# First RMS norm: the rstd scaling moves from a Vector pass into the transposing matmul through a per-block diagonal, with the squares in their own scratch

A Trainium2 kernel in raw Bass, reviewed for correctness before it was run.

## The reference

~~~python
import math
import jax, jax.numpy as jnp
from jax import lax
import numpy as np
D_MODEL = 1024
BATCH = 1
SEQ = 512
DEPTH = 1
N_META = 16
BLOCK = 128
WINDOW = 128
PAD_FRONT = BLOCK - N_META
ATTN_HEADS = 8
ATTN_KV_HEADS = 2
HEAD_DIM = 64
ROPE_THETA = 10000.0
ATTN_Q_W = ATTN_HEADS * HEAD_DIM
ATTN_KV_W = ATTN_KV_HEADS * HEAD_DIM
GLA_HEADS = 4
GLA_KEY_DIM = 64
GLA_VAL_DIM = 128
GLA_K_W = GLA_HEADS * GLA_KEY_DIM
GLA_V_W = GLA_HEADS * GLA_VAL_DIM
GLA_GATE_RANK = 16
GLA_GATE_NORM = 16.0
GLA_CHUNK = 64
N_GROUPS = 4
EXPERTS_PER_GROUP = 8
EXPERT_TOP_K = 2
EXPERT_FF = 256
NORM_EPS = 1e-6
MASK_VALUE = -1e30
IN_WIDTHS = (ATTN_Q_W, ATTN_KV_W, ATTN_KV_W,
             GLA_K_W, GLA_K_W, GLA_V_W, GLA_V_W,
             GLA_GATE_RANK,
             D_MODEL, D_MODEL)
IN_TOTAL = sum(IN_WIDTHS)
kernel_name = "hybrid_swa_sink_gla_hmoe_meta"
def rms_norm(x, w):
    xf = x.astype(jnp.float32)
    y = xf * lax.rsqrt(jnp.mean(xf * xf, axis=-1, keepdims=True) + NORM_EPS)
    return (y * w.astype(jnp.float32)).astype(x.dtype)
def rope(x, pos):
    half = HEAD_DIM // 2
    inv_freq = ROPE_THETA ** (-(jnp.arange(half, dtype=jnp.float32) * 2.0) / HEAD_DIM)
    ang = pos.astype(jnp.float32)[:, None] * inv_freq[None, :]
    cos = jnp.cos(ang)[None, :, None, :]
    sin = jnp.sin(ang)[None, :, None, :]
    xf = x.astype(jnp.float32)
    x1, x2 = xf[..., :half], xf[..., half:]
    return jnp.concatenate([x1 * cos - x2 * sin, x2 * cos + x1 * sin], axis=-1).astype(x.dtype)
def swa_with_sinks(q, k, v, sinks):
    B, T = q.shape[0], q.shape[1]
    nb = T // BLOCK
    G = ATTN_HEADS // ATTN_KV_HEADS
    qb = q.reshape(B, nb, BLOCK, ATTN_KV_HEADS, G, HEAD_DIM)
    kb = k.reshape(B, nb, BLOCK, ATTN_KV_HEADS, HEAD_DIM)
    vb = v.reshape(B, nb, BLOCK, ATTN_KV_HEADS, HEAD_DIM)
    pad5 = ((0, 0), (1, 0), (0, 0), (0, 0), (0, 0))
    k_band = jnp.concatenate([jnp.pad(kb, pad5)[:, :-1], kb], axis=2)
    v_band = jnp.concatenate([jnp.pad(vb, pad5)[:, :-1], vb], axis=2)
    k_meta = k[:, PAD_FRONT:BLOCK]
    v_meta = v[:, PAD_FRONT:BLOCK]
    scale = 1.0 / math.sqrt(HEAD_DIM)
    s_band = jnp.einsum('bnqhgd,bnkhd->bnhgqk', qb, k_band).astype(jnp.float32) * scale
    s_meta = jnp.einsum('bnqhgd,bmhd->bnhgqm', qb, k_meta).astype(jnp.float32) * scale
    q_idx = jnp.arange(nb)[:, None] * BLOCK + jnp.arange(BLOCK)[None, :]
    k_idx = (jnp.arange(nb)[:, None] - 1) * BLOCK + jnp.arange(2 * BLOCK)[None, :]
    dq = q_idx[:, :, None] - k_idx[:, None, :]
    band_ok = (dq >= 0) & (dq < WINDOW) & (k_idx[:, None, :] >= BLOCK)
    meta_idx = PAD_FRONT + jnp.arange(N_META)
    meta_ok = meta_idx[None, None, :] <= q_idx[:, :, None]
    s_band = jnp.where(band_ok[None, :, None, None], s_band, MASK_VALUE)
    s_meta = jnp.where(meta_ok[None, :, None, None], s_meta, MASK_VALUE)
    sink = jnp.broadcast_to(sinks.astype(jnp.float32).reshape(1, 1, ATTN_KV_HEADS, G, 1, 1),
                            s_meta.shape[:-1] + (1,))
    p = jax.nn.softmax(jnp.concatenate([s_meta, s_band, sink], axis=-1), axis=-1)
    p_meta = p[..., :N_META].astype(v.dtype)
    p_band = p[..., N_META:N_META + 2 * BLOCK].astype(v.dtype)
    o = (jnp.einsum('bnhgqk,bnkhd->bnqhgd', p_band, v_band)
         + jnp.einsum('bnhgqm,bmhd->bnqhgd', p_meta, v_meta))
    return o.reshape(B, T, ATTN_Q_W)
def gla_chunked(q, k, v, gk):
    B, T, H, DK = q.shape
    DV = v.shape[-1]
    n = T // GLA_CHUNK
    def chunks(a):
        return a.astype(jnp.float32).reshape(B, n, GLA_CHUNK, H, a.shape[-1]).transpose(0, 3, 1, 2, 4)
    qc = chunks(q) * (DK ** -0.5)
    kc, vc, gc = chunks(k), chunks(v), chunks(gk)
    b = jnp.cumsum(gc, axis=-2)
    b_mid = b[..., GLA_CHUNK // 2:GLA_CHUNK // 2 + 1, :]
    b_last = b[..., -1:, :]
    att = jnp.einsum('bhnid,bhnjd->bhnij', qc * jnp.exp(b - b_mid), kc * jnp.exp(b_mid - b))
    causal = jnp.tril(jnp.ones((GLA_CHUNK, GLA_CHUNK), dtype=bool))
    att = jnp.where(causal, att, 0.0)
    o_intra = jnp.einsum('bhnij,bhnjv->bhniv', att, vc)
    chunk_kv = jnp.einsum('bhnjd,bhnjv->nbhdv', kc * jnp.exp(b_last - b), vc)
    chunk_decay = jnp.exp(b_last[..., 0, :]).transpose(2, 0, 1, 3)
    def step(state, inp):
        kv, dec = inp
        return dec[..., None] * state + kv, state
    _, states = lax.scan(step, jnp.zeros((B, H, DK, DV), jnp.float32), (chunk_kv, chunk_decay))
    o_inter = jnp.einsum('bhnid,nbhdv->bhniv', qc * jnp.exp(b), states)
    o = (o_intra + o_inter).transpose(0, 2, 3, 1, 4).reshape(B, T, H, DV)
    return o.astype(v.dtype)
def hier_moe(xn, router_group, router_expert, w_gate, w_up, w_down):
    xf = xn.astype(jnp.float32)
    g_logits = xf @ router_group.astype(jnp.float32)
    g_prob = jax.nn.softmax(g_logits, axis=-1)
    g_idx = jnp.argmax(g_logits, axis=-1)
    g_w = jnp.take_along_axis(g_prob, g_idx[:, None], axis=-1)
    e_logits_all = jnp.einsum('nd,gde->nge', xf, router_expert.astype(jnp.float32))
    e_logits = jnp.take_along_axis(e_logits_all, g_idx[:, None, None], axis=1)[:, 0]
    top_v, top_i = lax.top_k(e_logits, EXPERT_TOP_K)
    top_p = jax.nn.softmax(top_v, axis=-1) * g_w
    e_w = jnp.sum(jax.nn.one_hot(top_i, EXPERTS_PER_GROUP, dtype=jnp.float32) * top_p[..., None], axis=1)
    combine = (jax.nn.one_hot(g_idx, N_GROUPS, dtype=jnp.float32)[:, :, None] * e_w[:, None, :]).astype(xn.dtype)
    y = jnp.zeros_like(xn)
    for g in range(N_GROUPS):
        hg = jax.nn.silu(jnp.einsum('nd,edf->nef', xn, w_gate[g])) * jnp.einsum('nd,edf->nef', xn, w_up[g])
        y = y + jnp.einsum('nef,efd->nd', hg * combine[:, g, :, None], w_down[g])
    return y
def hybrid_layer(h, valid, pos, norm1_w, w_in, q_norm_w, k_norm_w, attn_sinks, gla_gate_up,
                 gla_gate_bias, gla_norm_w, w_attn_branch, w_gla_branch, w_out, norm2_w,
                 router_group, router_expert, expert_w_gate, expert_w_up, expert_w_down):
    B, T, D = h.shape
    xn = rms_norm(h, norm1_w)
    proj = xn @ w_in
    parts = []
    off = 0
    for w in IN_WIDTHS:
        parts.append(proj[..., off:off + w])
        off += w
    qa, ka, va, qg, kg, vg, rg, gdown, gate_a, gate_g = parts
    qa = rope(rms_norm(qa.reshape(B, T, ATTN_HEADS, HEAD_DIM), q_norm_w), pos)
    ka = rope(rms_norm(ka.reshape(B, T, ATTN_KV_HEADS, HEAD_DIM), k_norm_w), pos)
    va = va.reshape(B, T, ATTN_KV_HEADS, HEAD_DIM)
    y_attn = swa_with_sinks(qa, ka, va, attn_sinks) @ w_attn_branch
    gk = jax.nn.log_sigmoid((gdown @ gla_gate_up + gla_gate_bias).astype(jnp.float32)) / GLA_GATE_NORM
    gk = gk.reshape(B, T, GLA_HEADS, GLA_KEY_DIM)
    kg = kg.reshape(B, T, GLA_HEADS, GLA_KEY_DIM) * valid[None, :, None, None]
    og = gla_chunked(qg.reshape(B, T, GLA_HEADS, GLA_KEY_DIM), kg,
                     vg.reshape(B, T, GLA_HEADS, GLA_VAL_DIM), gk)
    og = rms_norm(og, gla_norm_w) * jax.nn.silu(rg.reshape(B, T, GLA_HEADS, GLA_VAL_DIM))
    y_gla = og.reshape(B, T, GLA_V_W) @ w_gla_branch
    merged = jax.nn.sigmoid(gate_a) * y_attn + jax.nn.sigmoid(gate_g) * y_gla
    h = h + (merged @ w_out) * valid[None, :, None]
    xn2 = rms_norm(h, norm2_w).reshape(B * T, D)
    y_ffn = hier_moe(xn2, router_group, router_expert, expert_w_gate, expert_w_up, expert_w_down)
    return h + y_ffn.reshape(B, T, D) * valid[None, :, None]
def setup_inputs(seed: int = 0) -> dict:
    key = jax.random.key(seed)
    ks = jax.random.split(key, 20)
    f32 = jnp.float32
    def nrm(k, shape, scale):
        return jax.random.normal(k, shape, f32) * scale
    L = DEPTH
    E = EXPERTS_PER_GROUP
    return {
        "x": nrm(ks[0], (BATCH, SEQ, D_MODEL), 1.0),
        "meta_tokens": nrm(ks[1], (N_META, D_MODEL), 1.0),
        "norm1_w": 1.0 + nrm(ks[2], (L, D_MODEL), 0.02),
        "w_in": nrm(ks[3], (L, D_MODEL, IN_TOTAL), D_MODEL ** -0.5),
        "q_norm_w": 1.0 + nrm(ks[4], (L, HEAD_DIM), 0.02),
        "k_norm_w": 1.0 + nrm(ks[5], (L, HEAD_DIM), 0.02),
        "attn_sinks": nrm(ks[6], (L, ATTN_HEADS), 0.5),
        "gla_gate_up": nrm(ks[7], (L, GLA_GATE_RANK, GLA_K_W), GLA_GATE_RANK ** -0.5),
        "gla_gate_bias": nrm(ks[8], (L, GLA_K_W), 0.02),
        "gla_norm_w": 1.0 + nrm(ks[9], (L, GLA_VAL_DIM), 0.02),
        "w_attn_branch": nrm(ks[10], (L, ATTN_Q_W, D_MODEL), ATTN_Q_W ** -0.5),
        "w_gla_branch": nrm(ks[11], (L, GLA_V_W, D_MODEL), GLA_V_W ** -0.5),
        "w_out": nrm(ks[12], (L, D_MODEL, D_MODEL), D_MODEL ** -0.5),
        "norm2_w": 1.0 + nrm(ks[13], (L, D_MODEL), 0.02),
        "router_group": nrm(ks[14], (L, D_MODEL, N_GROUPS), D_MODEL ** -0.5),
        "router_expert": nrm(ks[15], (L, N_GROUPS, D_MODEL, E), D_MODEL ** -0.5),
        "expert_w_gate": nrm(ks[16], (L, N_GROUPS, E, D_MODEL, EXPERT_FF), D_MODEL ** -0.5),
        "expert_w_up": nrm(ks[17], (L, N_GROUPS, E, D_MODEL, EXPERT_FF), D_MODEL ** -0.5),
        "expert_w_down": nrm(ks[18], (L, N_GROUPS, E, EXPERT_FF, D_MODEL), EXPERT_FF ** -0.5),
    }
def reference(x, meta_tokens, norm1_w, w_in, q_norm_w, k_norm_w, attn_sinks, gla_gate_up,
              gla_gate_bias, gla_norm_w, w_attn_branch, w_gla_branch, w_out, norm2_w,
              router_group, router_expert, expert_w_gate, expert_w_up, expert_w_down):
    B, S, D = x.shape
    meta = jnp.broadcast_to(meta_tokens.astype(x.dtype)[None], (B, N_META, D))
    h = jnp.concatenate([jnp.zeros((B, PAD_FRONT, D), x.dtype), meta, x], axis=1)
    T = h.shape[1]
    idx = jnp.arange(T)
    valid = (idx >= PAD_FRONT).astype(x.dtype)
    pos = idx - PAD_FRONT
    for l in range(DEPTH):
        h = hybrid_layer(h, valid, pos, norm1_w[l], w_in[l], q_norm_w[l], k_norm_w[l],
                         attn_sinks[l], gla_gate_up[l], gla_gate_bias[l], gla_norm_w[l],
                         w_attn_branch[l], w_gla_branch[l], w_out[l], norm2_w[l],
                         router_group[l], router_expert[l], expert_w_gate[l],
                         expert_w_up[l], expert_w_down[l])
    return h[:, BLOCK:]
_drawn_inputs = setup_inputs
def setup_inputs(seed=0):
    import zlib
    import numpy as np
    out = dict(_drawn_inputs(seed))
    spreads = {}
    factors = {'q_norm_w': 8.0,
     'k_norm_w': 7.59,
     'attn_sinks': 8.0,
     'gla_gate_bias': 7.129,
     'gla_norm_w': 3.216,
     'norm2_w': 2.89}
    for name, (base, spread) in spreads.items():
        noise = np.random.default_rng([zlib.crc32(name.encode()), seed]).standard_normal(out[name].shape)
        drawn = base * np.exp(spread * noise) if base else spread * noise
        out[name] = __import__('jax').numpy.asarray(drawn.astype(out[name].dtype))
    for name, factor in factors.items():
        out[name] = (out[name] * factor).astype(out[name].dtype)
    return out
~~~

## The kernel before

This version passed the check below.

Parts that the change does not touch are left out, as marked.

~~~python
from contextlib import ExitStack
import numpy as np
import concourse.bass as bass
from concourse import mybir
F32 = mybir.dt.float32
F32R = mybir.dt.float32r
BF16 = mybir.dt.bfloat16
U32 = mybir.dt.uint32
I32 = mybir.dt.int32
ALU = mybir.AluOpType
ACT = mybir.ActivationFunctionType
AX = mybir.AxisListType
D = 1024
T = 512
P = 128
NB = T // P
KT = D // P
NM = 16
XC = NM + T
HQ, HKV, DH = 8, 2, 64
GH, GK, GV = 4, 64, 128
GC = 64
NCH = T // GC
RANK = 16
NG, EPG, FF = 4, 8, 256
NE = NG * EPG
EPS = 1e-6
SCALE = DH ** -0.5
NEG = -1e30
CW = 256
SLOT = 64
PAIRS = NE // 2
BODIES = PAIRS // 2
PART = 32
PARTS = (0, 2, 3, 5)
PACK = PART + NM
GU_BANK = (0, 1)
H_BANK = (2, 3)
DOWN_BANKS = ((4, 5), (6, 7))
ROWS_BANKS = (0, 1, 2, 3)
W_BANKS = (4, 7)
OH_BANK = (5, 6)
SCATTER_BANKS = (4, 7, 5, 6)
LAST_BANKS = (0, 1, 2, 3, 4, 5, 6, 7)
PICK_BANKS = (1, 2, 3, 5)
FIRST_FLIP_BANK = 6
TOTAL_BANK = 0
QA, KA, QG, KG, VG, RG, GD, GA, GG = 0, 512, 768, 1024, 1280, 1792, 2304, 2320, 3344
LOGITS = 2 * NG + NE
WO = 22
KW = P + NM
CST = {}
# ... lines 53 to 57 left out
NCST = _o
def shape_tables():
# ... lines 60 to 79 left out
    put("slots", np.tile(np.arange(1, SLOT + 1, dtype=np.float32), (P, 1)))
# ... lines 81 to 84 left out
    put("tok", np.concatenate([np.tile(np.arange(NB, dtype=np.float32) * P - 2 * T, (P, 1)), i.astype(np.float32)], 1))
# ... lines 86 to 125 left out
CHUNKS = weight_chunks()
NCHUNK = len(CHUNKS)
EARLY_DMAS = 2
CONST_DMAS = 18
# ... lines 130 to 195 left out
SCHEDULE = schedule()
RG_ORDER = [step[1:] for step in SCHEDULE if step[0] == "unit" and CHUNKS[step[1]][0] == "rg"]
def layer_kernel(nc, x, meta_tokens, norm1_w, w_in, q_norm_w, k_norm_w, attn_sinks, gla_gate_up, gla_gate_bias,
                 gla_norm_w, w_attn_branch, w_gla_branch, w_out, norm2_w, router_rows, norm2_rows,
                 expert_w_gate, expert_w_up, expert_w_down, table, triangle, rows_hbm, out):
    with ExitStack() as ctx:
        def sb(name, shape, dt=F32):
            return ctx.enter_context(nc.sbuf_tensor(name, shape, dt))
        def sem(name):
            return ctx.enter_context(nc.semaphore(name))
# ... lines 206 to 237 left out
        G = 82 * K1
# ... lines 239 to 263 left out
        Q = G + 64 * K1 + 256
# ... lines 265 to 267 left out
        Y = Q + 8 * K1
# ... lines 269 to 290 left out
        tabm = more("tabm", [NM, 2, DH])
        kvm = more("kvm", [P, CW])
        km, vm = kvm[0:NM, 0:P], kvm[:, P:2 * P]
        kT = more("kT", [P, NB, KW])
        zm = more("zm", [P, 2, NM])
        lm = more("lm", [P, 2, NM])
        bm = more("bm", [P, 2, NM])
        kgm = at("kgm", 81 * K1, [NM, CW])
        dec = more("dec", [P, 2 * NCH])
        att_stat = more("att_stat", [P, 2, 5, HQ])
        xpm = at("xpm", G + 52 * K1, [P, KT, PACK], F32R)
        gdp = at("gdp", G + 40 * K1, [P, KT, PACK], F32R)
        gd_hi, gd_lo, xm_hi, xm_lo = (t[:, :, a:a + NM] for t in (gdp, xpm) for a in (0, PART))
        norm1_b = at("norm1_b", G + 24 * K1, [P, D])
        norm1_1 = at("norm1_1", G + 28 * K1, [1, D])
        gdT = at("gdT", G + 64 * K1 + 256 + 4 * K1 + 512, [RANK + 1, XC])
        g_l = g_q1
        xj = at("xj", G + 32 * K1, [NM, D])
        reset = at("reset", Y + 16 * K1, [P, T])
        xnT = [at(f"xnT{i}", 4 * i * K1, [P, KT, P]) for i in range(2)]
        xs = [at(f"xs{i}", (8 + 4 * i) * K1, [P, D]) for i in range(2)]
        WE = arena_size - 96 * K1
        place = [80 * K1]
        logits = more("logits", [P, NB, LOGITS])
        group_max = more("group_max", [P, NB, 8])
        group = more("group", [P, NB, 4, NG])
        in_group = more("in_group", [P, NB, NE])
        best = more("best", [P, NB, 8])
        second = more("second", [P, NB, NE])
        e_tmp = more("e_tmp", [P, NB, NE])
        b1 = more("b1", [P, NB, 12])
        chosen = more("chosen", [P, NB, NE], F32R)
        rank = more("rank", [P, NB, NE])
        n_round = more("n_round", [P, 12])
        rounds_i = more("rounds_i", [P, 1], I32)
        info = more("info", [P, NB, PAIRS, 8], BF16)
        row_no = more("row_no", [P, PAIRS], U32)
# ... lines 328 to 351 left out
        tiles = [ctx.enter_context(nc.psum_tensor(f"bank{i}", [P, 512], F32)) for i in range(8)]
# ... lines 353 to 356 left out
        s_early = sem("table_loaded")
        s_const = sem("constants_loaded")
        s_w = [sem(f"weights{i}_loaded") for i in range(2)]
        s_hi = sem("weights_hi")
        s_lo = sem("weights_lo")
        s_half_hi = sem("first_columns_hi")
        s_half_lo = sem("first_columns_lo")
        s_part = sem("first_parts_copied")
        s_ones = sem("ones_set")
        s_out = sem("out_stored")
        s_set = sem("constants_set")
        s_set2 = sem("gate_rows_set")
        s_reset = sem("chunk_starts_set")
        s_vm0 = sem("meta_values_cleared")
        s_pm = sem("meta_probs_kept")
        s_sumsq = sem("x_squares_summed")
        s_mean = sem("x_means")
        s_rstd = sem("x_rstd")
        s_xr = sem("x_scaled")
        s_xhi = sem("xT_hi")
        s_xlo = sem("meta_xT_lo")
        s_l = sem("log_terms")
        s_diff = sem("decay_differences")
        s_exp = sem("decay_exps")
        s_gla_in = sem("gla_inputs")
        s_square = sem("norm_squares")
        s_mean2 = sem("norm_means")
        s_norm = sem("norm_rstd")
        s_krope = sem("k_roped")
        s_qrope = sem("q_roped")
        s_re = sem("rg_exp")
        s_ogn = sem("gla_out_normed")
        s_max = sem("score_max")
        s_prob = sem("probs_ready")
        s_es = sem("sink_terms")
        s_pv = sem("pv_done")
        s_ohi = sem("oT_hi")
# ... lines 394 to 505 left out
        def _(pe):
# ... lines 507 to 546 left out
            def first_outputs():
# ... lines 548 to 552 left out
                for ks in (range(KT - 1), (KT - 1,)):
# ... lines 554 to 558 left out
                    for i, (ps, wh, wl) in enumerate(pair):
                        for k in ks:
                            pe.wait_ge(s_mlo, k + 1)
                            last = nc.tensor.matmul(ps[:, 0:CW], mlo[:, 0, k, :], wh[:, k, :], start=False, stop=(k == KT - 1))
                        if ks[-1] == KT - 1:
                            last.then_inc(banks.done(("unit", WO + i, 0)), 1)
            pe.wait_ge(s_early, EARLY_DMAS * 16)
            pe.wait_ge(s_ones, 3)
            for step in SCHEDULE:
                kind = step[0]
                if kind == "xin":
                    for half in range(2):
                        ps = banks.take(pe, "unit", ("norm1", half))
                        nc.tensor.matmul(ps[:, :], ones[0:1, :].bitcast(F32), norm1_1[:, half * 512:(half + 1) * 512],
                                         start=True, stop=True).then_inc(banks.done(("norm1", half)), 1)
                elif kind == "xT":
                    for b in range(NB):
                        pe.wait_ge(s_xr, b + 1)
                        for half in range(2):
                            ps = banks.take(pe, "x", ("xT", b, half))
                            for k in range(4):
                                src = xr[:, b, :].rearrange("p (c k) -> p k c", k=KT)[:, 4 * half + k, :]
                                last = nc.tensor.transpose(ps[:, k * P:(k + 1) * P], src, ident)
                            last.then_inc(banks.done(("xT", b, half)), 1)
                elif kind == "xm" and step[1] == 1:
                    pe.wait_ge(s_xr, NB + 1)
                    ps = banks.take(pe, "T", "xmT")
                    for k in range(KT):
                        src = xm[:, :].rearrange("p (c k) -> p k c", k=KT)[:, k, :]
                        last = nc.tensor.transpose(ps[:, k * NM:(k + 1) * NM], src, ident[0:NM, 0:NM])
                    last.then_inc(banks.done("xmT"), 1)
                elif kind == "unit":
                    _, c, u = step
                    name, c0, n, kt = CHUNKS[c]
                    if c in (WO, WO + 1) and u == 0:
                        if c == WO:
                            first_outputs()
                        continue
                    if c in (0, 1) and u == 0:
                        if c == 0:
                            first_units()
# ... lines 600 to 635 left out
                elif kind == "gates":
                    j = step[1]
                    pe.wait_ge(s_const, (CONST_DMAS - EARLY_DMAS) * 16)
                    pe.wait_ge(*banks.emptied(("unit", 0, 0)))
                    ps = banks.take(pe, "unit", ("z", j))
                    nc.tensor.matmul(ps[:, :], gate_up[:, j * P:(j + 1) * P], gdT[:, NM:XC],
                                     start=True, stop=True).then_inc(banks.done(("z", j)), 1)
                    if j == 0:
                        continue
# ... lines 645 to 712 left out
                elif kind == "kT":
# ... lines 714 to 718 left out
                    ps = banks.take(pe, "T", "kTm")
                    nc.tensor.transpose(ps[:, 0:NM], krm[:, :], ident[0:NM, 0:NM]).then_inc(banks.done("kTm"), 1)
                elif kind == "qT":
                    b = step[1]
# ... lines 723 to 727 left out
                elif kind == "S":
# ... lines 729 to 734 left out
                    for j in range(2):
# ... lines 736 to 738 left out
                        k = kT[j * DH:(j + 1) * DH, :, :].rearrange("p b c -> p (b c)")[:, first:first + width]
                        nc.tensor.matmul(ps[:, 0:width], q, k, start=True, stop=True).then_inc(banks.done(("S", b, i, j)), 1)
                elif kind == "PT":
                    _, b, i = step
                    n0 = 2 * (4 * b + i)
                    for j in range(2):
# ... lines 745 to 748 left out
                        if b > 0:
                            nc.tensor.transpose(ps[:, 0:128], p[:, 0:128], ident)
                        nc.tensor.transpose(ps[:, 128:256], p[:, own:own + P], ident).then_inc(banks.done(("PT", b, i, j)), 1)
                elif kind == "metaT":
                    b = step[1]
                    pe.wait_ge(s_pm, 8 * (b + 1))
                    ps = banks.take(pe, "T", step)
                    nc.tensor.transpose(ps[:, 0:P], pm[b % 2][:, :, :], ident).then_inc(banks.done(step), 1)
                elif kind == "vmeta":
                    pe.wait_ge(*banks.emptied(("unit", 5, "m")))
                    ps = banks.take(pe, "T", step)
                    nc.tensor.matmul(ps[:, 0:P], C("copies", NM), vm[0:NM, :], start=True, stop=True).then_inc(banks.done(step), 1)
                elif kind == "PV":
                    _, b, i = step
# ... lines 763 to 811 left out
                elif kind == "rank":
# ... lines 813 to 821 left out
                    nc.tensor.matmul(rank_ps[:, b * NE:(b + 1) * NE], tri_r[:, :], chosen[:, b, :],
                                     start=(b == 0), stop=True).then_inc(s_ranked, 1)
                    if b == NB - 1:
                        pe.wait_ge(banks.free[TOTAL_BANK], banks.uses[TOTAL_BANK])
# ... lines 826 to 999 left out
        def _(sp):
# ... lines 1001 to 1006 left out
            for b in range(NB):
                sp.dma_start(h[:, b, :], x[0, b * P:(b + 1) * P, :]).then_inc(s_x[b], 16)
            for c in range(2):
                load_w(c)
            sp.dma_start(xm[:, :], meta_tokens).then_inc(s_meta, 16)
            for dst, src in consts[EARLY_DMAS:]:
                sp.dma_start(dst, src).then_inc(s_const, 16)
            for c in range(2, NCHUNK):
                load_w(c)
            def load(pair, s, gate_up, slots=(0, 1)):
                for j in slots:
                    e = pair * 2 + j
                    for i, w in ((0, expert_w_gate), (1, expert_w_up)) if gate_up else ((2, expert_w_down),):
                        src = w[0].rearrange("g e a n -> (g e) a n")[bass.ds(e, 1), :, :]
                        src = src.rearrange("o (p k) n -> p (o k) n", p=P) if gate_up else \
                            src.rearrange("o (k p) n -> p (o k) n", p=P)
                        sp.dma_start(we[s][j][i][:, :, :], src).then_inc((s_wgu if gate_up else s_wd)[s], 16)
            def reload(i, n):
                for s in range(2):
# ... lines 1026 to 1059 left out
        def _(act):
            link = chain(act, s_act)
            for dst, src in consts[:EARLY_DMAS]:
                act.dma_start(dst, src).then_inc(s_early, 16)
            norms = [0]
            def squares(src, rows, width):
                if norms[0]:
                    act.wait_ge(s_mean2, norms[0])
                norms[0] += 1
                nc.scalar.activation(n_sq[0:rows, 0:width], src, ACT.Square).then_inc(s_square, 1)
            def scaled_rows(b):
                if b >= 2:
                    act.wait_ge(s_xsd[b - 2], 16)
                act.wait_ge(s_r2, b + 1)
                nc.scalar.activation(xs[b % 2][:, :].rearrange("p (k c) -> p c k", k=KT),
                                     h[:, b, :].rearrange("p (c k) -> p c k", k=KT), ACT.Copy,
                                     scale=b1[:, b, 5:6]).then_inc(s_xs_loc[b], 1)
            def exps(b):
                act.wait_ge(s_rdiff, b + 1)
                nc.scalar.activation(group[:, b, 3, :], logits[:, b, 0:NG], ACT.Exp, scale=b1[:, b, 5:6], bias=b1[:, b, 6:7],
                                     accum_out=b1[:, b, 8:9]).then_inc(s_rexp, 1)
                nc.scalar.activation(b1[:, b, 9:10], b1[:, b, 7:8], ACT.Exp, scale=b1[:, b, 5:6]).then_inc(s_rexp, 1)
            for step in SCHEDULE:
                kind = step[0]
# ... lines 1084 to 1100 left out
                elif kind == "qrope":
                    b = step[1]
                    act.wait_ge(*banks.emptied(("unit", 6, b)))
                    act.wait_ge(*banks.emptied(("unit", 7, b)))
                    squares(q_tok[:, b, :], P, 512)
                elif kind == "ognorm":
                    b = step[1]
                    act.wait_ge(*banks.emptied(("glao", b)))
                    squares(og[b][:, :], P, 512)
                elif kind == "xin":
                    act.wait_ge(s_set, 1)
                    nc.scalar.activation(rstd[:, 15:16], stat[:, 15:16], ACT.Square)
                    for half in range(2):
                        act.wait_ge(*banks.filled(("norm1", half)))
                        nc.scalar.activation(norm1_b[:, half * 512:(half + 1) * 512], banks.get(("norm1", half))[:, :],
                                             ACT.Copy).then_inc(banks.read(("norm1", half)), 1)
                    for b in range(NB):
                        act.wait_ge(s_x[b], 16)
                        nc.scalar.activation(xr[:, b, :], h[:, b, :], ACT.Square,
                                             accum_out=stat[:, b:b + 1]).then_inc(s_sumsq, 1)
                elif kind == "xT":
                    for b in range(NB):
                        for half in range(2):
                            act.wait_ge(*banks.filled(("xT", b, half)))
                            nc.scalar.activation(xhi[:, 4 * half:4 * half + 4, NM + b * P:NM + (b + 1) * P],
                                                 banks.get(("xT", b, half))[:, :].rearrange("p (k t) -> p k t", k=4),
                                                 ACT.Copy).then_inc(s_xhi, 1)
                elif kind == "xm" and step[1] == 0:
                    act.wait_ge(s_meta, 16)
                    nc.scalar.activation(xj[:, :], xm[:, :], ACT.Square,
                                         accum_out=stat[0:NM, NB:NB + 1]).then_inc(s_sumsq, 1)
                elif kind == "xm":
                    act.wait_ge(*banks.emptied("xmT"))
                    nc.scalar.activation(xm_hi, xmf[:, :, :], ACT.Copy).then_inc(s_xhi, 1)
                elif kind == "unit":
                    _, c, u = step
                    name, c0, n, kt = CHUNKS[c]
# ... lines 1138 to 1156 left out
                    elif name == "qg":
                        nc.scalar.activation(g_q[:, u, :], ps[:, :], ACT.Copy, scale=GK ** -0.5).then_inc(banks.read(step), 1)
                    elif name == "kg" and u != "m":
                        nc.scalar.activation(g_k[:, u, :], ps[:, :], ACT.Copy).then_inc(banks.read(step), 1)
# ... lines 1161 to 1175 left out
                    elif name == "rg":
                        o = (c - 8) * CW
                        nc.scalar.activation(rgs[:, u, o:o + CW], ps[:, 0:CW], ACT.Exp, scale=-1.0).then_inc(s_re, 1)
                    else:
                        j = (c - 10) // 2 * 2 + u
                        dst = sig_a if name == "ga" else sig_g
                        nc.scalar.activation(dst[:, j, :], ps[:, :], ACT.Exp, scale=-1.0).then_inc(banks.read(step), 1)
                elif kind == "z":
                    act.wait_ge(s_const, (CONST_DMAS - EARLY_DMAS) * 16)
                    for j in range(3):
                        act.wait_ge(*banks.emptied(("z", j) if j < 2 else "zm"))
# ... lines 1187 to 1191 left out
                elif kind == "decay":
                    s = 1.0 / 16.0
                    act.wait_ge(s_diff, 1)
                    nc.scalar.activation(g_q1[:, :, :], g_d[:, :, :], ACT.Exp, scale=s).then_inc(s_exp, 1)
                    nc.scalar.activation(g_k1[:, :, :], g_d[:, :, :], ACT.Exp, scale=-s).then_inc(s_exp, 1)
                    nc.scalar.activation(g_q3[:, :, :], g_b[:, :, :], ACT.Exp, scale=s).then_inc(s_exp, 1)
                    act.wait_ge(s_diff, 2)
                    nc.scalar.activation(g_k4[:, :, :], g_k4[:, :, :], ACT.Exp, scale=s).then_inc(s_exp, 1)
                    act.wait_ge(s_diff, 3)
                    nc.scalar.activation(lm[:, :, :], lm[:, :, :], ACT.Exp, scale=s).then_inc(s_exp, 1)
                    nc.scalar.activation(dec[:, :], chunks_of(g_b)[:, :, GC - 1], ACT.Exp, scale=s).then_inc(s_exp, 1)
                elif kind == "glao":
                    b = step[1]
                    act.wait_ge(*banks.filled(step))
                    nc.scalar.activation(og[b][:, :], banks.get(step)[:, :], ACT.Copy).then_inc(banks.read(step), 1)
                elif kind == "kT":
# ... lines 1208 to 1210 left out
                    act.wait_ge(*banks.filled("kTm"))
                    nc.scalar.activation(kT[:, :, P:KW], banks.get("kTm")[:, 0:NM].unsqueeze(1).to_broadcast([P, NB, NM]), ACT.Copy).then_inc(banks.read("kTm"), 1)
                elif kind == "qT":
                    b = step[1]
# ... lines 1215 to 1249 left out
                elif kind == "hT":
# ... lines 1251 to 1263 left out
                    if n == 4 * NB - 1:
                        nc.scalar.activation(ident_b[:, :], ident, ACT.Copy).then_inc(s_ident, 1)
                elif kind == "rstd":
                    if step[1] < NB - 1:
                        scaled_rows(step[1])
                elif kind == "rowhi":
# ... lines 1270 to 1274 left out
                    nc.scalar.activation(mhi[:, b, :, :], by_chunk(b), ACT.Copy,
                                         scale=b1[:, b, 5:6]).then_inc(s_rowhi, 1)
                elif kind == "weigh":
                    exps(step[1])
# ... lines 1279 to 1331 left out
        def _(dve):
            link = chain(dve, s_dve)
            norms = [0]
            def norm_mean(src, rows, groups, width):
                norms[0] += 1
                c0 = 8 * (norms[0] % 2)
# ... lines 1338 to 1342 left out
                nc.vector.tensor_scalar(mean, mean, 1.0 / width, EPS,
                                        ALU.mult, ALU.add).then_inc(s_mean2, 1)
            nc.vector.memset(stat[:, :], 1.0).then_inc(s_set, 1)
            nc.vector.memset(ones[:, :].bitcast(F32), 1.0).then_inc(s_ones, 1)
            for t in (gdp, xpm):
                nc.vector.memset(t[:, :, NM:PART].bitcast(F32), 0.0).then_inc(s_ones, 1)
            nc.vector.memset(minus_half[:, :], -0.5).then_inc(s_set, 1)
            def tt(o, a, b, op):
                return link(nc.vector.tensor_tensor(o, a, b, op))
            def bc(t, shape, axis=2):
# ... lines 1353 to 1377 left out
                nc.vector.tensor_tensor(row_no[:, 2 * j + s:2 * j + s + 1], slots[:, 1:2], row_block[:, s:s + 1],
                                        ALU.add).then_inc(s_idx[s], 1)
            for step in SCHEDULE:
                kind = step[0]
                if kind in ("prep", "lo"):
                    c = step[1]
                    wl, raw, wh = split(wlo, c, gd_lo), w_view(wraw[c % 2], c), split(whi, c, gd_hi)
                    if c == 1:
                        dve.wait_ge(s_half_hi, 1)
                        nc.vector.tensor_tensor(wl[:, :, 0:P], raw[:, :, 0:P], wh[:, :, 0:P].bitcast(F32),
                                                ALU.subtract).then_inc(s_half_lo, 1)
                        wl, raw, wh = wl[:, :, P:CW], raw[:, :, P:CW], wh[:, :, P:CW]
                    dve.wait_ge(s_hi, c + 1)
                    nc.vector.tensor_tensor(wl, raw, wh.bitcast(F32), ALU.subtract).then_inc(s_lo, 1)
                elif kind == "xin":
                    for half in range(2):
                        dve.wait_ge(*banks.emptied(("norm1", half)))
                    for b in range(NB):
                        for ahead in (0, 1) if b == 0 else (b + 1,):
                            if ahead < NB:
                                dve.wait_ge(s_sumsq, ahead + 1)
                                nc.vector.tensor_scalar(stat[:, ahead:ahead + 1], stat[:, ahead:ahead + 1], 1.0 / D, EPS,
                                                        ALU.mult, ALU.add).then_inc(s_mean, 1)
                        dve.wait_ge(s_rstd, b + 1)
                        nc.vector.scalar_tensor_tensor(xr[:, b, :], h[:, b, :], rstd[:, b:b + 1], norm1_b[:, :],
                                                       ALU.mult, ALU.mult).then_inc(s_xr, 1)
                elif kind == "xT":
                    for b in range(NB):
                        for half in range(2):
                            dve.wait_ge(s_xhi, 2 * b + half + 1)
                            cols_ = slice(NM + b * P, NM + (b + 1) * P)
                            nc.vector.tensor_tensor(xlo[:, 4 * half:4 * half + 4, cols_],
                                                    banks.get(("xT", b, half))[:, :].rearrange("p (k t) -> p k t", k=4),
                                                    xhi[:, 4 * half:4 * half + 4, cols_].bitcast(F32), ALU.subtract)\
                                .then_inc(banks.read(("xT", b, half)), 1)
                elif kind == "xm" and step[1] == 0:
                    dve.wait_ge(s_sumsq, NB + 1)
                    nc.vector.tensor_scalar(stat[0:NM, NB:NB + 1], stat[0:NM, NB:NB + 1], 1.0 / D, EPS,
                                            ALU.mult, ALU.add).then_inc(s_mean, 1)
                    dve.wait_ge(s_rstd, NB + 1)
                    nc.vector.tensor_scalar(xm[:, :], xm[:, :], rstd[0:NM, NB:NB + 1], None, ALU.mult).then_inc(s_xr, 1)
                elif kind == "xm":
                    dve.wait_ge(s_const, (CONST_DMAS - EARLY_DMAS) * 16)
                    dve.wait_ge(*banks.filled("xmT"))
                    ps = banks.get("xmT")[:, 0:KT * NM].rearrange("p (k m) -> p k m", k=KT)
# ... lines 1423 to 1467 left out
                elif kind == "z":
                    dve.wait_ge(s_const, (CONST_DMAS - EARLY_DMAS) * 16)
                    nc.vector.tensor_scalar(nsinks[:, :], sinks[:, :], -1.0, None, ALU.mult).then_inc(s_set, 1)
                    for j in range(2):
# ... lines 1472 to 1493 left out
                    full = [P, 2 * NCH, GC]
                    nc.vector.tensor_tensor(dv, bv, bv[:, :, GC // 2:GC // 2 + 1].to_broadcast(full), ALU.subtract).then_inc(s_diff, 1)
                    nc.vector.tensor_tensor(k4, bv[:, :, GC - 1:GC].to_broadcast(full), bv, ALU.subtract).then_inc(s_diff, 1)
                    nc.vector.tensor_tensor(lm[:, :, :], zm[:, :, NM - 1:NM].to_broadcast([P, 2, NM]), zm[:, :, :],
                                            ALU.subtract).then_inc(s_diff, 1)
# ... lines 1499 to 1610 left out
                elif kind == "rstd":
                    b = step[1]
                    dve.wait_ge(s_sq2, 4 * (b + 1))
                    link(nc.vector.tensor_reduce(b1[:, b, 4:5], b1[:, b, 0:4], AX.X, ALU.add))
                    nc.vector.tensor_scalar(b1[:, b, 4:5], b1[:, b, 4:5], 1.0 / D, EPS, ALU.mult, ALU.add).then_inc(s_m2, 1)
                elif kind == "route":
                    b = step[1]
# ... lines 1618 to 1759 left out
        def _(pool):
            link = chain(pool, s_pool)
            norms = [0]
            def tt(o, a, b, op=ALU.mult):
                return nc.gpsimd.tensor_tensor(o, a, b, op)
            def rms(rows, groups):
                norms[0] += 1
                c0 = 8 * (norms[0] % 2)
                pool.wait_ge(s_mean2, norms[0])
                tt(rstd[0:rows, 0:groups], stat[0:rows, c0:c0 + groups], minus_half[0:rows, 0:groups], ALU.pow)\
                    .then_inc(s_norm, 1)
                pool.wait_ge(s_norm, norms[0])
            def rope(x_, cosw, sinw, xn, t, dst, rows, groups, done, count):
                hh = DH // 2
                rms(rows, groups)
                link(tt(xn, x_, rstd[0:rows, 0:groups].unsqueeze(2).to_broadcast([rows, groups, DH])))
                tt(t[:, :, 0:hh], xn[:, :, hh:DH], sinw[:, :, 0:hh])
                link(tt(t[:, :, hh:DH], xn[:, :, 0:hh], sinw[:, :, hh:DH]))
                link(tt(xn, xn, cosw))
                tt(dst, xn, t, ALU.add).then_inc(done, 1)
                pool.wait_ge(done, count)
            nc.gpsimd.memset(gdT[:, :], 1.0).then_inc(s_set2, 1)
            nc.gpsimd.memset(kvm[:, P:2 * P], 0.0).then_inc(s_vm0, 1)
            nc.gpsimd.memset(reset[:, :], 1.0).then_inc(s_reset, 1)
            pool.wait_ge(s_reset, 1)
            nc.gpsimd.memset(reset[:, 0:T:GC], 0.0).then_inc(s_reset, 1)
            for step in SCHEDULE:
                kind = step[0]
                if kind == "xin":
                    pool.wait_ge(s_set, 2)
                    for b in range(NB):
                        pool.wait_ge(s_mean, b + 1)
                        tt(rstd[:, b:b + 1], stat[:, b:b + 1], minus_half[:, b:b + 1], ALU.pow).then_inc(s_rstd, 1)
                elif kind == "xm" and step[1] == 0:
                    pool.wait_ge(s_mean, NB + 1)
                    tt(rstd[0:NM, NB:NB + 1], stat[0:NM, NB:NB + 1], minus_half[0:NM, 0:1], ALU.pow).then_inc(s_rstd, 1)
                    pool.wait_ge(s_early, EARLY_DMAS * 16)
                    pool.wait_ge(s_const, (CONST_DMAS - EARLY_DMAS) * 16)
                    for i, (t, w) in enumerate((("cc", 0), ("ss", 1), ("cc", 2), ("ss", 3))):
                        tt(tab[:, i, :, :], C(t).rearrange("p (b d) -> p b d", d=DH),
                           qk_w[:, w:w + 1, :].to_broadcast([P, NB, DH]))
                    tt(tabm[:, 0, :], C("ccm", NM), qk_w[0:NM, 2, :])
                    link(tt(tabm[:, 1, :], C("ssm", NM), qk_w[0:NM, 3, :]))
                    tt(tri_r[:, :], k_tok[:, 0, :], k_tok[:, 0, :]).then_inc(s_tri, 1)
                    tt(router[:, :, :], router[:, :, :], norm2_r[:, :].unsqueeze(2).to_broadcast([P, KT, LOGITS])).then_inc(s_router, 1)
                elif kind == "krope":
                    for b in range(NB):
                        pool.wait_ge(*banks.emptied(("unit", 5, b)))
                    pool.wait_ge(*banks.emptied(("unit", 5, "m")))
                    v = k_tok[:, :, :].rearrange("p b (g d) -> p (b g) d", d=DH)
                    rms(P, 8)
                    xn, t = view(n_x, P, 8), view(n_t, P, 8)
                    link(tt(xn, v, rstd[:, 0:8].unsqueeze(2).to_broadcast([P, 8, DH])))
                    hh = DH // 2
                    for g in range(HKV):
# ... lines 1815 to 1817 left out
                        link(tt(xh, xh, tab[:, 2, :, :]))
                    tt(v, xn, t, ALU.add).then_inc(s_krope, 1)
                    pool.wait_ge(s_krope, 1)
                    m = km[:, 0:P].rearrange("p (g d) -> p g d", d=DH)
                    rope(m, tabm[:, 0:1, :].to_broadcast([NM, HKV, DH]), tabm[:, 1:2, :].to_broadcast([NM, HKV, DH]),
                         view(n_x, NM, HKV), view(n_t, NM, HKV), krm[:, :].rearrange("p (g d) -> p g d", d=DH),
                         NM, HKV, s_krope, 2)
                elif kind == "S":
                    _, b, i = step
                    if i == 0 and b >= 2:
                        pool.wait_ge(*banks.filled(("metaT", b - 2)))
                    for j in range(2):
                        n = 2 * (4 * b + i) + j
                        pool.wait_ge(s_prob, n + 1)
                        nc.gpsimd.tensor_copy(pm[b % 2][:, 2 * i + j, :], prob[n % 4][:, P:KW]).then_inc(s_pm, 1)
                elif kind == "qrope":
                    b = step[1]
                    pool.wait_ge(*banks.emptied(("unit", 6, b)))
                    pool.wait_ge(*banks.emptied(("unit", 7, b)))
                    q = q_tok[:, b, :].rearrange("p (g d) -> p g d", d=DH)
                    rope(q, tab[:, 0, b:b + 1, :].to_broadcast([P, HQ, DH]), tab[:, 1, b:b + 1, :].to_broadcast([P, HQ, DH]),
                         view(n_x, P, HQ), view(n_t, P, HQ), q, P, HQ, s_qrope, b + 1)
                elif kind == "unit" and CHUNKS[step[1]][0] == "rg":
                    _, c, u = step
                    pool.wait_ge(*banks.emptied(step))
                    r = rgs[:, u, (c - 8) * CW:(c - 7) * CW].rearrange("p (h v) -> p h v", v=GV)
                    link(tt(r, r, gla_w[:, :].unsqueeze(1).to_broadcast([P, 2, GV])))
                elif kind == "ognorm":
                    b = step[1]
                    pool.wait_ge(*banks.emptied(("glao", b)))
                    o = og[b][:, :].rearrange("p (h v) -> p h v", v=GV)
                    rms(P, GH)
                    link(tt(o, o, rstd[:, 0:GH].unsqueeze(2).to_broadcast([P, GH, GV])))
                    tt(rgs[:, b, :], og[b][:, :], rgs[:, b, :]).then_inc(s_ogn, 1)
                elif kind == "rstd":
                    b = step[1]
                    if b == NB - 1:
                        pool.wait_ge(*banks.emptied(("unit", NCHUNK - 2, b)))
                        nc.gpsimd.memset(xg[:, :, :], 0.0).then_inc(s_rows0, 1)
                        link(nc.gpsimd.memset(pause[:, :], 0.0))
                    pool.wait_ge(s_m2, b + 1)
                    tt(b1[:, b, 5:6], b1[:, b, 4:5], minus_half[:, 0:1], ALU.pow).then_inc(s_r2, 1)
            def gather(j, s, m):
                pool.wait_ge(s_idx[s], m + 1)
                tt(pause[:, 1 + s:2 + s], pause[:, 0:1], pause[:, 0:1], ALU.add).then_inc(s_seen[s], 1)
                nc.gpsimd.indirect_dma_start(out=xg[:, s, :], out_offset=None, in_=rows_hbm,
                                             in_offset=bass.IndirectOffsetOnAxis(ap=row_no[:, 2 * j + s:2 * j + s + 1], axis=0),
                                             bounds_check=T - 1, oob_is_err=False).then_inc(s_xg[s], 16)
            pool.wait_ge(s_rows0, 1)
            for b in range(NB):
                pool.wait_ge(s_xsd[b], 16)
            pool.wait_ge(s_rounds, 1)
            rounds = pool.value_load(rounds_i[0:1, 0:1], min_val=1, max_val=T // SLOT)
            with pool.Fori(0, rounds) as r:
                for j in range(1, BODIES + 1):
                    m = r * BODIES + j
                    for s in range(2):
                        pool.wait_ge(s_xt[2 * s + 1], m)
                        c = (3 if j < BODIES else 5) + s
                        tt(pause[:, c:c + 1], pause[:, 0:1], pause[:, 0:1], ALU.add)
                        gather(j % BODIES, s, m)
            for s in range(2):
                pool.wait_ge(s_xg[s], rounds * (16 * BODIES))
                tt(pause[:, 7 + s:8 + s], pause[:, 0:1], pause[:, 0:1], ALU.add)
_INS = ["x", "meta_tokens", "norm1_w", "w_in", "q_norm_w", "k_norm_w", "attn_sinks", "gla_gate_up", "gla_gate_bias",
# ... lines 1883 to 1892 left out
def kernel(**inputs):
# ... lines 1894 to 1898 left out
    for name in _INS:
        a = np.ascontiguousarray(inputs[name])
        arrays[f"in_{name}"] = a
        args.append(nc.dram_tensor(f"in_{name}", a.shape, mybir.dt.from_np(a.dtype), kind="ExternalInput").ap())
    table = shape_tables()
    arrays["table"] = table
    args.append(nc.dram_tensor("table", table.shape, F32, kind="ExternalInput").ap())
    arrays["triangle"] = np.triu(np.ones((P, P), np.float32), 1)
    args.append(nc.dram_tensor("triangle", (P, P), F32, kind="ExternalInput").ap())
    args.append(nc.dram_tensor("rows_hbm", (T, D), F32, kind="Internal").ap())
    args.append(nc.dram_tensor("out", (1, T, D), F32, kind="ExternalOutput").ap())
# ... lines 1910 to 1913 left out
~~~

## The change

The change shortens the path from the arrival of x to the transposed, normalised activations. The Vector engine multiplies x by the norm weight as soon as a block has landed. Meanwhile the Scalar engine sums squares, already divided by D, with the squares themselves going into separate scratch, and GpSimd forms rstd and a diagonal matrix from the sums. The PE then multiplies each block by that diagonal instead of the identity, so transposing and row scaling become one instruction.

~~~diff
--- before.py
+++ after.py
@@ -305,8 +305,11 @@
         norm1_1 = at("norm1_1", G + 28 * K1, [1, D])
         gdT = at("gdT", G + 64 * K1 + 256 + 4 * K1 + 512, [RANK + 1, XC])
         g_l = g_q1
         xj = at("xj", G + 32 * K1, [NM, D])
+        x_sq = at("x_sq", G, [P, D])
+        diag = at("diag", G + 4 * K1, [P, NB, P])
+        eps = at("eps", G + 6 * K1, [P, 1])
         reset = at("reset", Y + 16 * K1, [P, T])
         xnT = [at(f"xnT{i}", 4 * i * K1, [P, KT, P]) for i in range(2)]
         xs = [at(f"xs{i}", (8 + 4 * i) * K1, [P, D]) for i in range(2)]
         WE = arena_size - 96 * K1
@@ -371,9 +374,10 @@
         s_pm = sem("meta_probs_kept")
         s_sumsq = sem("x_squares_summed")
         s_mean = sem("x_means")
         s_rstd = sem("x_rstd")
-        s_xr = sem("x_scaled")
+        s_xr = sem("x_weighted")
+        s_diag = sem("x_rstd_diagonal")
         s_xhi = sem("xT_hi")
         s_xlo = sem("meta_xT_lo")
         s_l = sem("log_terms")
         s_diff = sem("decay_differences")
@@ -573,13 +577,14 @@
                                          start=True, stop=True).then_inc(banks.done(("norm1", half)), 1)
                 elif kind == "xT":
                     for b in range(NB):
                         pe.wait_ge(s_xr, b + 1)
+                        pe.wait_ge(s_diag, b + 1)
                         for half in range(2):
                             ps = banks.take(pe, "x", ("xT", b, half))
                             for k in range(4):
                                 src = xr[:, b, :].rearrange("p (c k) -> p k c", k=KT)[:, 4 * half + k, :]
-                                last = nc.tensor.transpose(ps[:, k * P:(k + 1) * P], src, ident)
+                                last = nc.tensor.matmul(ps[:, k * P:(k + 1) * P], src, diag[:, b, :], start=True, stop=True)
                             last.then_inc(banks.done(("xT", b, half)), 1)
                 elif kind == "xm" and step[1] == 1:
                     pe.wait_ge(s_xr, NB + 1)
                     ps = banks.take(pe, "T", "xmT")
@@ -1115,9 +1120,9 @@
                         nc.scalar.activation(norm1_b[:, half * 512:(half + 1) * 512], banks.get(("norm1", half))[:, :],
                                              ACT.Copy).then_inc(banks.read(("norm1", half)), 1)
                     for b in range(NB):
                         act.wait_ge(s_x[b], 16)
-                        nc.scalar.activation(xr[:, b, :], h[:, b, :], ACT.Square,
+                        nc.scalar.activation(x_sq[:, :], h[:, b, :], ACT.Square, scale=D ** -0.5,
                                              accum_out=stat[:, b:b + 1]).then_inc(s_sumsq, 1)
                 elif kind == "xT":
                     for b in range(NB):
                         for half in range(2):
@@ -1392,16 +1397,10 @@
                 elif kind == "xin":
                     for half in range(2):
                         dve.wait_ge(*banks.emptied(("norm1", half)))
                     for b in range(NB):
-                        for ahead in (0, 1) if b == 0 else (b + 1,):
-                            if ahead < NB:
-                                dve.wait_ge(s_sumsq, ahead + 1)
-                                nc.vector.tensor_scalar(stat[:, ahead:ahead + 1], stat[:, ahead:ahead + 1], 1.0 / D, EPS,
-                                                        ALU.mult, ALU.add).then_inc(s_mean, 1)
-                        dve.wait_ge(s_rstd, b + 1)
-                        nc.vector.scalar_tensor_tensor(xr[:, b, :], h[:, b, :], rstd[:, b:b + 1], norm1_b[:, :],
-                                                       ALU.mult, ALU.mult).then_inc(s_xr, 1)
+                        dve.wait_ge(s_x[b], 16)
+                        nc.vector.tensor_tensor(xr[:, b, :], h[:, b, :], norm1_b[:, :], ALU.mult).then_inc(s_xr, 1)
                 elif kind == "xT":
                     for b in range(NB):
                         for half in range(2):
                             dve.wait_ge(s_xhi, 2 * b + half + 1)
@@ -1786,13 +1785,18 @@
             for step in SCHEDULE:
                 kind = step[0]
                 if kind == "xin":
                     pool.wait_ge(s_set, 2)
+                    pool.wait_ge(s_early, EARLY_DMAS * 16)
+                    link(nc.gpsimd.memset(eps[:, :], EPS))
                     for b in range(NB):
-                        pool.wait_ge(s_mean, b + 1)
+                        pool.wait_ge(s_sumsq, b + 1)
+                        link(tt(stat[:, b:b + 1], stat[:, b:b + 1], eps[:, :], ALU.add))
                         tt(rstd[:, b:b + 1], stat[:, b:b + 1], minus_half[:, b:b + 1], ALU.pow).then_inc(s_rstd, 1)
+                        pool.wait_ge(s_rstd, b + 1)
+                        tt(diag[:, b, :], ident, rstd[:, b:b + 1].to_broadcast([P, P])).then_inc(s_diag, 1)
                 elif kind == "xm" and step[1] == 0:
-                    pool.wait_ge(s_mean, NB + 1)
+                    pool.wait_ge(s_mean, 1)
                     tt(rstd[0:NM, NB:NB + 1], stat[0:NM, NB:NB + 1], minus_half[0:NM, 0:1], ALU.pow).then_inc(s_rstd, 1)
                     pool.wait_ge(s_early, EARLY_DMAS * 16)
                     pool.wait_ge(s_const, (CONST_DMAS - EARLY_DMAS) * 16)
                     for i, (t, w) in enumerate((("cc", 0), ("ss", 1), ("cc", 2), ("ss", 3))):
~~~

## The check

The check is the build for the chip, then a run in the instruction-level simulator with its race detector on. The run must end, and the outputs must be finite and agree with the reference within bounds. The ways it can end:

A. it passes
B. a data race: two accesses to the same memory (SBUF, PSUM or DRAM) that nothing orders, a PSUM bank conflict among them
C. a semaphore race: a wait that different increments can meet, or an increment or clear that is not ordered with a wait and can change what the wait sees
D. deadlock or hang: instructions wait on each other for ever, whether the build finds the cycle, the simulator stops, or the run times out
E. NaN or inf turns up in an output or on the way
F. wrong values: finite, but they differ from the reference by more than the check allows
G. a read of memory that was never written or still holds another tile's data, or an access out of bounds
H. the build refuses the kernel: no space, an operand or instruction that the hardware rules do not allow, or a check of the builder such as low-precision accumulation
I. the chip stops the program with an error

## The review, before the run

**Arithmetic.** `scale=D ** -0.5` is exactly 1/32, so `accum_out` holds mean(x²). GpSimd adds `eps` and raises to -0.5. `matmul(ps, src, diag)` gives the sum over p of xr[p,c]·diag[p,t], which is x[t,c]·w[c]·rstd[t], the layout that the transpose produced. `ident`, `rstd` and `diag` are fp32, and plain fp32 matmuls already exist (`norm1`, `gates`). The result moves only by rounding. Safe.

**PSUM.** Four closed groups with `start=True` share one bank at disjoint columns. The Trainium skill's PSUM page says that such a start clears only the written-bits, not the data. No group accumulates later. Bank take, done and read counts are unchanged. Safe.

**Semaphores.**
- `s_sumsq`: four increments from `xin` and one from `xm`. GpSimd waits for b+1, DVE for 5.
- `s_mean`: only the `xm` increment is left, and the wait was changed to `pool.wait_ge(s_mean, 1)`.
- `s_rstd`: still five. DVE's `NB + 1` is met.
- `s_xr`: still five.
- `s_diag`: four, against PE waits 1 to 4.
- `s_x[b]`: one DMA of 16. ACT and DVE both wait for 16.

**Deadlock.** DVE's `xin` no longer depends on GpSimd. GpSimd needs `s_set`, `s_early` and `s_sumsq`, and none of these depends on `xT`. No cycle was found.

**GpSimd order.** The `eps` memset and the in-place add are both linked. `pow` is followed by `pool.wait_ge(s_rstd, b + 1)` before `diag` reads `rstd`. `ident` is covered by `s_early`, the same wait that PE relies on. `diag` has a separate slice per b. Safe.

**xr and norm1_b.** Only DVE now writes `xr`. `norm1_b` is covered by `banks.emptied(("norm1", half))`, and PE waits on `s_xr`. Safe.

**Space.** `x_sq` takes G to G+4K. `diag` is 4·128·4 = 2 KiB, G+4K to G+6K. `eps` follows. They do not overlap each other, `kgm` (81K to 82K) or `norm1_b` at G+24K. Other tiles at G are declared in omitted lines. If `g_q` and `g_k` lie there, they are written only after PE has consumed `xT`. An early constant load at that address would also be a race, and this cannot be ruled out from the text.

**x_sq, the place that deserves the least trust.** The old code gave each block its own destination, `xr[:, b, :]`. The new code writes the same 4 KiB four times: `nc.scalar.activation(x_sq[:, :], h[:, b, :], ACT.Square, ...)`. The only wait between two trips is `act.wait_ge(s_x[b], 16)`. That is met by an input DMA which knows nothing of the previous activation.

ACT never waits on `s_sumsq`, and the instruction is not linked. Write b+1 therefore follows write b by queue order alone. Nobody reads the contents, so values cannot suffer. The check, however, asks for an ordering of overlapping accesses.

On GpSimd, the rest of the kernel does not rely on queue order for repeated writes. The two memsets of `reset` are separated by `pool.wait_ge(s_reset, 1)`. `rope` links its last read of `xn` before overwriting it. Within one trip, the dummy `pause` writes go to different columns (1+s, and 3+s or 5+s), and those after the loop go to 7+s. These examples are on GpSimd, so they do not prove how ACT is judged. If the detector accepts in-order ACT writes, nothing else visible fails.

The Trainium skill's VectorE page warns that consecutive instructions overlap and that draining is no visibility fence. It measures read-after-write, not write-after-write.

A cure would be one scratch slice per block, or a wait on `s_sumsq` for b before trip b when b > 0.

Chances: A 0.41, B 0.47, C 0.02, D 0.02, E 0.01, F 0.03, G 0.01, H 0.03, I 0.00.

Forecast: B

## The result

The version failed with a data race.

~~~text
RaceCondition: Single-core race (core 0)
WRITE(x_sq_127) without proper synchronization with prior op WRITE(x_sq_127) which is Activation instruction #6, but this WRITE is only synchronized with Activation instructions through #0.
Prior Instruction I-4660 : ACT Activation wait:S[x0_loaded]>=16 out=[dt.float32@x_sq_127_set:[[1024, 128], [1, 1024]], dt.float32@stat_set:[[16, 128], [1, 1]]] in=[dt.float32@h_set:[[4096, 128], [1, 1024]], 0, 0.03125, 0] func=ActivationFunctionType.Square  update:S[x_squares_summed]++1
Current Instruction I-4662 : ACT Activation wait:S[x1_loaded]>=16 out=[dt.float32@x_sq_127_set:[[1024, 128], [1, 1024]], dt.float32@stat_set+1:[[16, 128], [1, 1]]] in=[dt.float32@h_set+1024:[[4096, 128], [1, 1024]], 0, 0.03125, 0] func=ActivationFunctionType.Square  update:S[x_squares_summed]++1
~~~

## The repair

A later version passed the same check. Against the failing version:

~~~diff
--- before.py
+++ after.py
@@ -300,21 +300,21 @@
         att_stat = more("att_stat", [P, 2, 5, HQ])
         xpm = at("xpm", G + 52 * K1, [P, KT, PACK], F32R)
         gdp = at("gdp", G + 40 * K1, [P, KT, PACK], F32R)
         gd_hi, gd_lo, xm_hi, xm_lo = (t[:, :, a:a + NM] for t in (gdp, xpm) for a in (0, PART))
         norm1_b = at("norm1_b", G + 24 * K1, [P, D])
         norm1_1 = at("norm1_1", G + 28 * K1, [1, D])
         gdT = at("gdT", G + 64 * K1 + 256 + 4 * K1 + 512, [RANK + 1, XC])
         g_l = g_q1
         xj = at("xj", G + 32 * K1, [NM, D])
-        x_sq = at("x_sq", G, [P, D])
-        diag = at("diag", G + 4 * K1, [P, NB, P])
-        eps = at("eps", G + 6 * K1, [P, 1])
+        x_sq = at("x_sq", G, [P, NB, D])
+        diag = at("diag", G + 16 * K1, [P, NB, P])
+        eps = at("eps", G + 18 * K1, [P, 1])
         reset = at("reset", Y + 16 * K1, [P, T])
         xnT = [at(f"xnT{i}", 4 * i * K1, [P, KT, P]) for i in range(2)]
         xs = [at(f"xs{i}", (8 + 4 * i) * K1, [P, D]) for i in range(2)]
         WE = arena_size - 96 * K1
         place = [80 * K1]
         logits = more("logits", [P, NB, LOGITS])
         group_max = more("group_max", [P, NB, 8])
         group = more("group", [P, NB, 4, NG])
         in_group = more("in_group", [P, NB, NE])
@@ -1115,19 +1115,19 @@
                 elif kind == "xin":
                     act.wait_ge(s_set, 1)
                     nc.scalar.activation(rstd[:, 15:16], stat[:, 15:16], ACT.Square)
                     for half in range(2):
                         act.wait_ge(*banks.filled(("norm1", half)))
                         nc.scalar.activation(norm1_b[:, half * 512:(half + 1) * 512], banks.get(("norm1", half))[:, :],
                                              ACT.Copy).then_inc(banks.read(("norm1", half)), 1)
                     for b in range(NB):
                         act.wait_ge(s_x[b], 16)
-                        nc.scalar.activation(x_sq[:, :], h[:, b, :], ACT.Square, scale=D ** -0.5,
+                        nc.scalar.activation(x_sq[:, b, :], h[:, b, :], ACT.Square, scale=D ** -0.5,
                                              accum_out=stat[:, b:b + 1]).then_inc(s_sumsq, 1)
                 elif kind == "xT":
                     for b in range(NB):
                         for half in range(2):
                             act.wait_ge(*banks.filled(("xT", b, half)))
                             nc.scalar.activation(xhi[:, 4 * half:4 * half + 4, NM + b * P:NM + (b + 1) * P],
                                                  banks.get(("xT", b, half))[:, :].rearrange("p (k t) -> p k t", k=4),
                                                  ACT.Copy).then_inc(s_xhi, 1)
                 elif kind == "xm" and step[1] == 0:
~~~

## Which parts matter

Each of these was run through the same check:

- only the part of the repair at lines 309 to 311 (from `x_sq = at("x_sq", G, [P, D])`) of the failing version: was refused by the build ("AssertionError: activation free size mismatch: AP[0] has 4096 elements per partition, AP[1] has 1024 elements per partition /   line 1914, in kernel: layer_kernel(nc, *args) /   line 1064, in layer_kernel: @block.scalar")
- only the part of the repair at lines 1124 to 1124 (from `nc.scalar.activation(x_sq[:, :], h[:, b, :], ACT.Square, scale=D ** -0`) of the failing version: was refused by the build ("IndexError: too many indices for AP: access pattern is 2-dimensional, but 3 were indexed /   line 1914, in kernel: layer_kernel(nc, *args) /   line 1064, in layer_kernel: @block.scalar")

## Why

**The fault.** The change gave the Square pass of `xin` a scratch tile of one block, `x_sq = at("x_sq", G, [P, D])`. All four trips of `for b in range(NB)` write it in full: `nc.scalar.activation(x_sq[:, :], h[:, b, :], ACT.Square, scale=D ** -0.5, ...)`.

Before the change the destination was `xr[:, b, :]`, a different slice on each trip, so no two of this loop's ACT writes overlapped.

**How the message comes about.** The two instructions in the report are the trips for b = 0 and b = 1. The prior one waits on `S[x0_loaded]>=16` and accumulates into `stat_set`. The current one waits on `S[x1_loaded]>=16` and accumulates into `stat_set+1`. Both have the same output on `x_sq_127_set`, 1024 elements on 128 partitions.

The only wait between them is `act.wait_ge(s_x[b], 16)`. It counts the load of block b into `h`, and that load does not depend on the earlier activation. The earlier activation raises `s_sumsq`, but ACT never waits on `s_sumsq` between the trips, and the call is not wrapped in `link`.

So nothing that ACT has waited for implies completion of Activation #6. The detector knows of Activation completions only "through #0", and it does not take ACT's program order as an ordering of these two writes.

The accumulator outputs are in separate columns of `stat`. The message lists them among the outputs, but the race it names is on `x_sq_127` alone.

**The repair.** Two pieces act together. The tile becomes `[P, NB, D]`, and the activation writes `x_sq[:, b, :]`. The four writes then go to four disjoint slices of 4 KiB, so no pair is left to order. This is a cure by removing the overlap, not a way of hiding it. No semaphore changes.

Each piece alone was refused by the build. With only the declarations changed, `x_sq[:, :]` has 4096 elements per partition against 1024 in the input. With only the activation line changed, a tile of two dimensions is indexed with three. These refusals show that the pieces need each other. They say nothing more about the race.

The new addresses of `diag` and `eps` do not treat the reported race. They follow from the larger tile, which now fills G to G+16K. At the old addresses, G+4K and G+6K, both would lie inside the slice for b = 1. `diag` now takes G+16K to G+18K and `eps` starts at G+18K, still below `norm1_b` at G+24K. Keeping the old addresses with the larger tile was not run.

**A smaller alternative, not run.** Keep the single block and add `act.wait_ge(s_sumsq, b)` before the activation when b > 0. ACT alone raises `s_sumsq` at this point, once per block, so the value b means that trips 0 to b-1 have finished. This orders the writes, but each square must then complete before the next one starts.

**Not settled.** The report shows one pair, 0 and 1. The code gives pairs 1–2 and 2–3 the same shape, but the run does not show them being flagged. The repaired version passed, so the rest of the change (the diagonal matmul, the moved rstd arithmetic and the new counts) is sound under this check.

## On a chip

Probably no harm on a chip. The change introduces the name `x_sq` and nothing in it reads that tile, while the sums go to separate columns of `stat`, so the order of the two scratch writes cannot reach a result. This rests on the code; no chip run is shown, and the Trainium skill's TensorE page says only that the ScalarE queue is strict FIFO, not how two overlapping writes land.

## The review in hindsight

The forecast was right. The deciding step was to compare the old destination `xr[:, b, :]` with the new `x_sq[:, :]` and then ask what separates two trips. The review found only `act.wait_ge(s_x[b], 16)`, "met by an input DMA which knows nothing of the previous activation". That is the pair the tool reports.

It left 0.41 on passing because its examples of ordered rewrites were all on GpSimd, which "do not prove how ACT is judged". Closer evidence was printed in ACT's own program. The helper `squares` rewrites `n_sq` on every call and, on each call after the first, does `act.wait_ge(s_mean2, norms[0])` before it. ACT also has its own `link = chain(act, s_act)`. Neither settles the detector's rule: DVE raises `s_mean2`, so that wait may be there for DVE's use of `n_sq` in lines left out, and no printed line of ACT's program uses `link`.

One gap is in the proposed cure. "One scratch slice per block" was offered without noting that a tile of 16 KiB at G would cover `diag` at G+4K and `eps` at G+6K. The review had just worked out those addresses, and the repair moved both.

## What to carry to other kernels

When a loop's throwaway output moves from a slice per trip to one shared scratch tile, look for a wait that covers the previous trip's write. This check rejected two writes on the same engine that only queue order separated, although nothing in the change reads the tile. A wait on the trip's input load does not count when that load does not depend on the earlier write. If the scratch is widened to one slice per trip, recompute the addresses of the tiles placed right behind it.
